# A change to a kernel

A Trainium2 kernel in Tile. Each change is traced through the code before it is run; then its result is given, and at the end why.

## The inputs

From the reference program:

~~~python
D_MODEL = 1024
BATCH = 1
SEQ = 512
DEPTH = 2
N_EVEN = (DEPTH + 1) // 2
N_ODD = DEPTH // 2
EPS = 1e-6
NEG = -1e30
TINY = 1e-30
Q_BLOCK = 128
D_FF = 2816
NUM_BUCKETS = 32
MAX_DISTANCE = 2048
N_BIAS_COLS = 16
MLA_HEADS = 8
MLA_Q_RANK = 256
MLA_KV_RANK = 128
MLA_NOPE = 64
MLA_ROPE = 32
MLA_V = 64
MLA_QK_DIM = MLA_NOPE + MLA_ROPE
ROPE_THETA = 10000.0
DIL_PATTERNS = ((128, 1), (512, 4), (2048, 16))
DIL_HEADS_PER_GROUP = 4
DIL_HEADS = DIL_HEADS_PER_GROUP * len(DIL_PATTERNS)
DIL_HEAD_DIM = 64
DIL_BIAS_COL0 = 0
SWA_HEADS = 8
SWA_KV_HEADS = 2
SWA_HEAD_DIM = 64
SWA_WINDOW = 128
SWA_BIAS_COL0 = 0
NSA_HEADS = 8
NSA_KV_HEADS = 2
NSA_HEAD_DIM = 64
NSA_CMP_LEN = 32
NSA_CMP_STRIDE = 16
NSA_CMP_HIDDEN = 128
NSA_SLC_BLOCK = 64
NSA_TOP_N = 16
NSA_WINDOW = 512
NSA_FORCE = 1e6
NSA_BIAS_COL0 = 8
AB_MLA_COLS = MLA_Q_RANK + MLA_KV_RANK + MLA_ROPE
AB_DIL_COLS = 3 * DIL_HEADS * DIL_HEAD_DIM
AB_IN = AB_MLA_COLS + AB_DIL_COLS
CD_IN = CD_SWA_COLS + CD_NSA_COLS
~~~

The reference program's inputs, by name, type and shape:

~~~text
x: float32 [1, 512, 1024]
rel_bias: float32 [32, 16]
ffn1_norm: float32 [2, 1024]
ffn1_w_gate: float32 [2, 1024, 2816]
ffn1_w_up: float32 [2, 1024, 2816]
ffn1_w_down: float32 [2, 2816, 1024]
mix_norm: float32 [2, 1024]
ffn2_norm: float32 [2, 1024]
ffn2_w_gate: float32 [2, 1024, 2816]
ffn2_w_up: float32 [2, 1024, 2816]
ffn2_w_down: float32 [2, 2816, 1024]
ab_w_in: float32 [1, 1024, 2720]
mla_q_a_norm: float32 [1, 256]
mla_w_q_b: float32 [1, 256, 768]
mla_kv_a_norm: float32 [1, 128]
mla_w_kv_b: float32 [1, 128, 1024]
mla_q_norm: float32 [1, 96]
mla_k_norm: float32 [1, 96]
dil_q_norm: float32 [1, 64]
dil_k_norm: float32 [1, 64]
ab_w_out: float32 [1, 768, 1024]
cd_w_in: float32 [1, 1024, 2072]
swa_q_norm: float32 [1, 64]
swa_k_norm: float32 [1, 64]
swa_sinks: float32 [1, 8]
nsa_q_norm: float32 [1, 64]
nsa_k_norm: float32 [1, 3, 64]
nsa_cmp_pos: float32 [1, 2, 32, 64]
nsa_cmp_w1: float32 [1, 2, 2048, 128]
nsa_cmp_w2: float32 [1, 2, 128, 64]
cd_w_out: float32 [1, 1024, 1024]
~~~

## The kernel

This version passes the check below. Parts that the changes do not touch are left out, as marked.

~~~python
import math
from contextlib import ExitStack, nullcontext
import numpy as np
import concourse.bass as bass
import concourse.tile as tile
from concourse import mybir
F32 = mybir.dt.float32
F32R = mybir.dt.float32r
I32 = mybir.dt.int32
AF = mybir.ActivationFunctionType
OP = mybir.AluOpType
AX = mybir.AxisListType
T = 512
D = 1024
KT = D // 128
FF = 2816
NF = FF // 128
HF = NF // 2
EPS = 1e-6
CONSTS = ("imask", "cs", "rgain", "lgain", "dgain", "mgain", "sgain", "ngain", "sinks", "cpos", "cw2", "cbig", "cok")
NORMS = 6
NB, NCOL = 32, 16
BIG = 1e30
EDGES = list(range(1, 17)) + [math.ceil(16 * 128 ** (k / 16)) for k in range(1, 16)]
FAMS = {"F0": (256, (0, 4), 1, 0, 128, 1),
        "F1": (128, (4, 8), 4, 0, 127, 1),
        "F2": (128, (8, 12), 4, 0, 124, 4),
        "F3": (256, (0, 8), 1, 0, 127, 1),
        "F4": (512, (8, 16), 1, 0, 511, 1)}
UNITS = {"x": 8, "xm": 16, "zz": 4, "z": 17, "o": 8, "qk": 4, "e": 9, "t": 6, "h": 2, "b": 5}
BANKS = {"s": 2, "t": 2, "o": 1, "q": 1, "f": 2}
TERMS = ((0, 0), (1, 0), (0, 1))
THIRDS = (0, 8, 15, 22)
PAIRED = (0, 4, 1, 5, 2, 6, 3, 7)
ORDER0 = """a10 !p0 a00 !h0 !h1 !p1 a11 a01 a20 a12 a02 !h2 s10 !s00 a21 s02 !h3 !s11 !s12 s01 !o0 !o1"""
SCALE_F, SCALE_D, SCALE_T, SCALE_W = "vgvg", "gavv", "ggav", "avgv"
SQUARE = "ggva"
PARTS0 = [1, 0], [3, 4, 5, 2]
ORDER1 = """c q0 C n S0 u0 !v D0 s00 q1 W0 s01 w00 u1 !S1 w01 !D1 W1 s10 !w10 s11 w11"""
PARTS1 = [5, 4], [2, 6], [1, 0, 3, 7]
def nat(x, i):
    return x[:, i * 128:(i + 1) * 128]
def res(x, i):
    return x.rearrange("p (s a) -> p a s", a=4)[:, i, :]
class Trunk:
    def __init__(self, ctx, tc, A):
        self.tc, self.nc, self.A = tc, tc.nc, A
        self.pu = ctx.enter_context(tc.tile_pool(name="pu", bufs=1))
        self.pw = ctx.enter_context(tc.tile_pool(name="pw", bufs=1))
        self.pc = ctx.enter_context(tc.tile_pool(name="pc", bufs=1))
        self.sm = ctx.enter_context(tc.tile_pool(name="sm", bufs=1))
        self.pd = ctx.enter_context(tc.tile_pool(name="pd", bufs=1, space=bass.MemoryType.DRAM))
        self.pp = ctx.enter_context(tc.tile_pool(name="pp", bufs=1, space=bass.MemoryType.PSUM))
        nc, c = self.nc, self.pc
        self.on = {"v": nc.vector, "g": nc.gpsimd}
        self.gn = c.tile([128, NORMS, KT], F32, name="gn")
        nc.sync.dma_start(self.gn, A["gains"])
        self.ones = c.tile([128, 128], F32, name="ones")
        nc.vector.memset(self.ones, 1.0)
        self.onesr = c.tile([128, 128], F32R, name="onesr")
        nc.vector.tensor_copy(self.onesr, self.ones)
    def load_consts(self):
        for n in CONSTS:
            t = self.pc.tile(list(self.A[n].shape), F32, name=n)
            setattr(self, n, t)
            self.nc.sync.dma_start(t, self.A[n])
    def consts(self):
        nc, c = self.nc, self.pc
        self.identr = c.tile([128, 128], F32R, name="identr")
        nc.vector.tensor_copy(self.identr, self.ident)
        for t, v in ((self.dgain, -0.125), (self.mgain, -96 ** -0.5)):
            nc.vector.tensor_scalar(t[:, 0:1], t[:, 0:1], t[:, 1:2], v, OP.mult, OP.mult)
        for t, k in ((self.sgain, 1), (self.ngain, 3)):
            for j in range(1, k + 1):
                nc.vector.tensor_scalar(t[:, j:j + 1], t[:, j:j + 1], t[:, 0:1], -0.125, OP.mult, OP.mult)
        nc.vector.tensor_scalar(self.sinks[:, 1], self.sinks[:, 0], -1.0, None, OP.mult)
    def u(self, tag, name, dt=F32):
        return self.pu.tile([128, 1024 if tag == "zz" else 512], dt, name=name, tag=tag, bufs=UNITS[tag])
    def doubled(self, name):
        t = self.u("zz", name)
        return [t[:, 0:512], t[:, 512:1024]]
    def ps(self, tag, name, dt=F32):
        return self.pp.tile([128, 512], dt, name=name, tag=tag, bufs=BANKS[tag])
    def small(self, shape, name, bufs=2):
        return self.sm.tile(shape, F32, name=name, tag=name, bufs=bufs)
    def mid(self, shape, name):
        return self.sm.tile(shape, F32, name=name, tag="mid", bufs=4)
    def ahead(self, mark):
        return self.tc.high_priority(offset=self.tc.cur_priority - mark)
    def emit(self, order, steps):
        mark = self.mark = self.tc.cur_priority
        for name in order.split():
            step, *args = steps[name.strip("!")[0]], *map(int, name.strip("!")[1:])
            if name[0] == "!":
                with self.ahead(mark):
                    step(*args)
            else:
                step(*args)
    def load(self, src):
        a, b = src.shape[1:]
        raw = self.pw.tile([128, a * b], F32, name="raw", tag="raw", bufs=3)
        self.nc.sync.dma_start(raw, src.rearrange("p a b -> p (a b)"))
        return raw
    def weight_parts(self, n):
        return (self.pw.tile([128, n], F32R, name="w" + t, tag="w" + t, bufs=2) for t in ("hi", "lo"))
    def weight(self, src):
        a, b = src.shape[1:]
        raw = self.load(src)
        hi, lo = self.weight_parts(a * b)
        with self.tc.high_priority(offset=1000):
            self.split(raw, hi, lo)
        return tuple(t.rearrange("p (a b) -> p a b", a=a) for t in (hi, lo))
    def parts(self, src):
        raw, r = self.load(src), []
        n = src.shape[2]
        for i in range(src.shape[1]):
            h, l = (self.u("e", "wp", F32R)[:, :n] for _ in range(2))
            self.split(raw[:, i * n:i * n + n], h, l)
            r.append((h, l))
        return r
    def weights(self, src, per):
        r = []
        for a0 in range(0, src.shape[1], per):
            a1 = min(a0 + per, src.shape[1])
            h, l = self.weight(src[:, a0:a1])
            r += [(h[:, i], l[:, i]) for i in range(a1 - a0)]
        return r
    def mm3(self, p, terms):
        for n, (w, x) in enumerate(terms):
            self.nc.tensor.matmul(p, lhsT=w, rhs=x, start=n == 0, stop=n == len(terms) - 1)
    def split(self, src, hi, lo, scale=None):
        nc = self.nc
        if scale is None:
            nc.scalar.copy(hi, src)
            nc.vector.tensor_tensor(lo, src, hi.bitcast(F32), OP.subtract)
        else:
            nc.scalar.activation(hi, src, AF.Copy, scale=scale)
            nc.vector.scalar_tensor_tensor(lo, src, scale, hi.bitcast(F32), OP.mult, OP.subtract)
    def norm_tile(self, j, d, spill=False, squares=True):
        nc = self.nc
        x = self.x[d]
        if spill:
            nc.sync.dma_start(self.xd[d], x)
        hi, lo = self.u("xm", "xh", F32R), self.u("xm", "xl", F32R)
        self.split(x, hi, lo, self.gn[:, j, d:d + 1])
        self.xg.setdefault(d, (hi, lo))
        if squares:
            self.squares(d)
    def norm_next(self, j, d, paired, spill=False):
        if not paired:
            self.norm_tile(j, d, spill)
            return
        self.squares(d)
        if d >= 4:
            self.norm_pair(j, d - 4)
    def norm_pair(self, j, p):
        nc = self.nc
        n = 14 * p // 2
        tags = (["xm"] * 16 + ["z"] * 12)[n:n + 7]
        g = [self.u("t", "xg") for _ in range(2)]
        for t, d in zip(g, (p, p + 4)):
            nc.scalar.activation(t, self.x[d], AF.Copy, scale=self.gn[:, j, d:d + 1])
        lo, hi = slice(0, 256), slice(256, 512)
        c = [self.u("t", "xc") for _ in range(2)]
        nc.gpsimd.tensor_tensor(c[0][:, lo], g[0][:, hi], g[0][:, lo], OP.subtract)
        nc.vector.tensor_tensor(c[0][:, hi], g[1][:, hi], c[0][:, lo], OP.subtract)
        nc.gpsimd.tensor_tensor(c[1][:, lo], g[1][:, hi], g[0][:, hi], OP.subtract)
        nc.vector.tensor_tensor(c[1][:, hi], g[1][:, lo], c[0][:, hi], OP.subtract)
        b = {}
        for m, (t, names) in enumerate(((g[1], ("21", "22")), (c[0], ("t1", "t2")), (c[1], ("t3", "t4")))):
            h, l = self.u(tags[2 * m], "xh", F32R), self.u(tags[2 * m + 1], "xl", F32R)
            self.split(t, h, l)
            for name, half in zip(names, (lo, hi)):
                b[name] = h[:, half], l[:, half]
        t = self.u(tags[6], "xh", F32R)
        b["11"] = t[:, lo], t[:, hi]
        self.split(g[0][:, lo], *b["11"])
        self.xg.append(b)
    def squares(self, d):
        nc, x = self.nc, self.x[d]
        if d == 0:
            self.sq = self.u("z", "sqa")
            nc.scalar.activation(self.sq, x, AF.Square)
        else:
            t = self.u("z", "sqt")
            nc.scalar.activation(t, x, AF.Square)
            nc.gpsimd.tensor_tensor(self.sq, self.sq, t, OP.add)
    def norm_scale(self, *sels):
        nc = self.nc
        sels = sels or (nat,)
        p, n = self.ps("q", "pss"), 4 * len(sels)
        for k in range(n):
            nc.tensor.matmul(p[:, k:k + 1], lhsT=sels[k // 4](self.sq, k % 4), rhs=self.ones[:, 0:1],
                             start=True, stop=True)
        r = self.small([128, n], "rms%d" % n)
        self.rsq(r, p[:, 0:n], D)
        return r
    def rsq(self, r, ss, n, s=None):
        nc = self.nc
        m = self.small(list(r.shape), "rsm")
        if s is None:
            nc.vector.tensor_scalar(m, ss, 1.0 / n, EPS, OP.mult, OP.add)
            self.rsqrt(r, m)
            return
        by = lambda x: x.rearrange("p (a b) -> p a b", a=4)
        sb = s[:, :, None].to_broadcast([128, 4, r.shape[1] // 4])
        nc.vector.tensor_tensor(by(m), by(ss), sb, OP.mult)
        nc.vector.tensor_tensor(by(m), by(m), sb, OP.mult)
        nc.vector.tensor_scalar(m, m, 1.0 / n, EPS, OP.mult, OP.add)
        self.rsqrt(r, m)
        nc.vector.tensor_tensor(by(r), by(r), sb, OP.mult)
    def rsqrt(self, r, m, t=None):
        nc = self.nc
        t = self.small(list(r.shape), "rst") if t is None else t
        nc.vector.tensor_scalar(r.bitcast(I32), m.bitcast(I32), -0.5, float(0x5F3759DF), OP.mult, OP.add)
        for _ in range(3):
            nc.vector.tensor_tensor(t, r, r, OP.mult)
            nc.vector.scalar_tensor_tensor(t, t, -0.5, m, OP.mult, OP.mult)
            nc.vector.scalar_tensor_tensor(r, t, 1.5, r, OP.add, OP.mult)
    def norm_wide(self):
        nc = self.nc
        h, l = self.u("z", "sqh", F32R), self.u("z", "sql", F32R)
        self.split(self.sq, h, l)
        p = self.ps("q", "pss")
        self.mm3(p, [(self.onesr, h), (self.onesr, l)])
        rb, m, t = (self.u("z", "rb") for _ in range(3))
        nc.vector.tensor_scalar(m, p, 1.0 / D, EPS, OP.mult, OP.add)
        self.rsqrt(rb, m, t)
        return rb
    def norm_narrow(self):
        nc = self.nc
        r = self.norm_scale()
        dg = self.u("z", "dg")
        for i in range(4):
            nc.vector.tensor_scalar(dg[:, i * 128:(i + 1) * 128], self.ident, r[:, i:i + 1], None, OP.mult)
        p = self.ps("q", "prb")
        nc.tensor.matmul(p, lhsT=self.ones, rhs=dg, start=True, stop=True)
        rb = self.u("z", "rb")
        nc.scalar.copy(rb, p)
        return rb
    def ffn(self, li, nj, out=None, setup=None, spill=False, w0=None):
        nc = self.nc
        gu, dn = self.A["gu"][li], self.A["dn"][li]
        xg = self.xg
        self.xg = {}
        atags = ["o"] * 8 + ["e"] * 9 + ["b"] * 3 + ["qk"] * 2
        for half in range(2):
            a = []
            for f in range(half * HF, (half + 1) * HF):
                w = w0 if f == 0 and w0 else self.weights(gu[f], 4)
                ps = self.ps("s", "pg"), self.ps("t", "pu")
                for n, p in enumerate(ps):
                    self.mm3(p, [(w[k][x][:, n * 128:n * 128 + 128], xg[k][y]) for k in range(KT) for x, y in TERMS])
                    if (f, n) == ((1, 0) if w0 else (0, 1)):
                        rb = self.norm_narrow() if w0 else self.norm_wide()
                    if (f, n) == (1, 0):
                        self.gated(a, first, rb, atags)
                if f == 0:
                    first = ps
                    continue
                self.gated(a, ps, rb, atags)
                if setup and f > 1:
                    next(setup, None)
            for d in PAIRED if half else range(KT):
                w = self.weights(dn[d][:, half * HF:half * HF + HF], 6)
                p = self.ps("f", "py")
                self.mm3(p, [(w[f][i], a[f][j]) for f in range(HF) for i, j in TERMS])
                nc.vector.scalar_tensor_tensor(self.x[d], p, 0.5, self.x[d], OP.mult, OP.add)
                if half:
                    if nj is not None:
                        self.norm_next(nj, d, False, spill)
                    if out is not None:
                        nc.sync.dma_start(out[:, d, :], self.x[d])
    def combined(self, src):
        nc = self.nc
        r = [self.load(src[:, 4 * n:4 * n + 4]).rearrange("p (a b) -> p a b", a=4) for n in range(2)]
        g, u = slice(0, 128), slice(128, 256)
        a11, a21, a12, a22 = r[0][:, :, g], r[0][:, :, u], r[1][:, :, g], r[1][:, :, u]
        with self.tc.high_priority(offset=1000):
            s = self.u("zz", "ws").rearrange("p (a b) -> p a b", a=4)
            v = self.u("b", "wv").rearrange("p (a b) -> p a b", a=4)
            s1, s2 = s[:, :, g], s[:, :, u]
            nc.gpsimd.tensor_tensor(s1, a21, a22, OP.add)
            nc.gpsimd.tensor_tensor(s2, s1, a11, OP.subtract)
            nc.gpsimd.tensor_tensor(a21, a11, a21, OP.subtract)
            nc.gpsimd.tensor_tensor(v, a12, s2, OP.subtract)
            w = {}
            for names, t, tags in ((("11", "s3"), r[0], None), (("s1", "s2"), s, "zz"), (("12", "22"), r[1], None),
                                   (("s4",), v, "qk")):
                hl = self.weight_parts(1024) if tags is None else [self.u(tags, "wc", F32R) for _ in range(2)]
                hl = [x.rearrange("p (a b) -> p a b", a=4) for x in hl]
                self.split(t, *hl)
                for name, cs in zip(names, (g, u)):
                    w[name] = [x[:, :, cs] for x in hl]
        return w
    def ffn_combined(self, li, nj, out=None, spill=False, paired=False):
        nc = self.nc
        gu, dn = self.A["gu"][li], self.A["dn"][li]
        xg = self.xg
        self.xg = [] if paired else {}
        atags = ["o"] * 8 + ["e"] * 8
        lo, hi = slice(0, 256), slice(256, 512)
        rb = None
        def product(p, w, x, first, last):
            n = 0
            for k in range(4):
                for i, j in TERMS:
                    nc.tensor.matmul(p, lhsT=w[i][:, k], rhs=xg[k][x][j], start=first and n == 0, stop=last and n == 11,
                                     skip_group_check=True)
                    n += 1
        for f0, f1 in zip(THIRDS, THIRDS[1:]):
            a = []
            for f in range(f0, f1):
                w = self.combined(gu[f])
                p, q = self.ps("s", "pg"), self.ps("t", "pu")
                ap, uu = self.u("b", "ap"), self.u("b", "uu")
                tg, tu = self.u("t", "tg"), self.u("t", "tu")
                product(p[:, lo], w["11"], "11", True, False)
                product(p[:, hi], w["s2"], "t2", False, False)
                product(q[:, lo], w["s1"], "t1", True, False)
                product(q[:, hi], w["22"], "t4", False, True)
                with self.tc.high_priority(offset=2000):
                    nc.scalar.copy(ap[:, lo], p[:, lo])
                    nc.vector.tensor_tensor(uu[:, lo], p[:, hi], ap[:, lo], OP.add)
                    nc.scalar.copy(ap[:, hi], q[:, lo])
                product(p[:, hi], w["s3"], "t3", False, True)
                product(p[:, lo], w["12"], "21", False, True)
                product(q[:, lo], w["s4"], "22", False, True)
                with self.tc.high_priority(offset=2000):
                    nc.vector.tensor_tensor(uu[:, hi], p[:, hi], ap[:, lo], OP.add)
                    nc.vector.tensor_tensor(tu[:, lo], q[:, hi], uu[:, hi], OP.add)
                if rb is None:
                    rb = self.norm_wide()
                with self.tc.high_priority(offset=2000):
                    nc.vector.tensor_tensor(tg[:, hi], q[:, lo], uu[:, lo], OP.add)
                    nc.vector.tensor_tensor(tg[:, lo], p[:, lo], rb[:, lo], OP.mult)
                nc.gpsimd.tensor_tensor(tu[:, hi], uu[:, hi], ap[:, hi], OP.add)
                nc.gpsimd.tensor_tensor(tg[:, hi], tg[:, hi], rb[:, hi], OP.mult)
                nc.gpsimd.tensor_tensor(tu, tu, rb, OP.mult)
                nc.scalar.activation(tg, tg, AF.Silu)
                nc.vector.tensor_tensor(tu, tu, tg, OP.mult)
                n = 2 * len(a)
                ah, al = self.u(atags[n], "ah", F32R), self.u(atags[n + 1], "al", F32R)
                self.split(tu, ah, al)
                a.append((ah, al))
            for d in PAIRED:
                w = self.weights(dn[d][:, f0:f1], 8)
                p = self.ps("f", "py")
                self.mm3(p, [(w[f][i], a[f][j]) for f in range(f1 - f0) for i, j in TERMS])
                nc.vector.scalar_tensor_tensor(self.x[d], p, 0.5, self.x[d], OP.mult, OP.add)
                if f1 == NF:
                    if nj is not None:
                        self.norm_next(nj, d, paired, spill)
                    if out is not None:
                        nc.sync.dma_start(out[:, d, :], self.x[d])
    def gated(self, a, ps, rb, atags):
        nc = self.nc
        tg, tu = self.u("t", "tg"), self.u("t", "tu")
        nc.vector.tensor_tensor(tg, ps[0], rb, OP.mult)
        nc.scalar.activation(tg, tg, AF.Silu)
        nc.vector.tensor_tensor(tu, ps[1], rb, OP.mult)
        nc.vector.tensor_tensor(tu, tu, tg, OP.mult)
        n = 2 * len(a)
        ah, al = self.u(atags[n], "ah", F32R), self.u(atags[n + 1], "al", F32R)
        self.split(tu, ah, al)
        a.append((ah, al))
    def load_x(self):
        nc = self.nc
        self.x, self.xg = [], {}
        self.xd = [self.pd.tile([128, T], F32, name="xd%d" % d, tag="xd%d" % d) for d in range(KT)]
        w, starts = [], [0, 1, 2, 4, 6]
        for d in range(KT):
            if d % 4 == 0:
                raw = self.pw.tile([128, 1024], F32, name="raw", tag="raw", bufs=3)
                parts = raw, *self.weight_parts(1024)
            if d in starts:
                n = min(e for e in starts + [KT] if e > d)
                r, h, l = (t[:, d % 4 * 256:((n - 1) % 4 + 1) * 256] for t in parts)
                nc.sync.dma_start(r, self.A["gu"][0][0][:, d:n].rearrange("p a b -> p (a b)"))
                self.split(r, h, l)
            w.append([t[:, d % 4 * 256:d % 4 * 256 + 256] for t in parts[1:]])
            t = self.u("x", "x")
            nc.sync.dma_start(t, self.A["xT"][:, d, :])
            self.x.append(t)
            self.norm_tile(0, d, squares=False)
        self.ident = self.pc.tile([128, 128], F32, name="ident")
        nc.sync.dma_start(self.ident, self.A["ident"])
        for d in range(KT):
            self.squares(d)
        return w
    def bias_build(self):
        nc = self.nc
        rel = self.pc.tile([NCOL, NB], F32, name="rel")
        nc.sync.dma_start(rel, self.A["rel"])
        self.load_consts()
        yield
        self.consts()
        v = [self.u("z", "v" + n)[:NCOL, :min(c + 127, T)] for n, (c, *_) in FAMS.items()]
        full = v[-1]
        nc.gpsimd.tensor_scalar(rel, rel, -1.0, None, OP.mult)
        nc.gpsimd.tensor_copy(full[:, 496:512], rel[:, 16:32])
        for n in range(16, NB):
            lo, hi = EDGES[n - 1], min(EDGES[n], T) if n < NB - 1 else T
            if lo < hi:
                nc.gpsimd.tensor_copy(full[:, T - hi:T - lo], rel[:, NB - 1 - n:NB - n].to_broadcast([NCOL, hi - lo]))
        for t, (c, _, dist, d0, d1, step) in list(zip(v, FAMS.values()))[:-1]:
            nc.gpsimd.memset(t, BIG)
            nc.gpsimd.tensor_copy(t[:, c - 1 - d1:c - d0:step],
                                  full[:, T - 1 - d1 * dist:T - d0 * dist:step * dist])
        yield
        self.bias, rows = {}, {}
        for (name, (c, cols, *_)), t in zip(FAMS.items(), v):
            n, w, hs = cols[1] - cols[0], t.shape[1], slice(*cols)
            self.bias[name] = self.pd.tile([n, 128, c + 127], F32, name="d" + name, tag="d" + name)
            rows[name] = self.pd.tile([n, c + 127], F32, name="r" + name, tag="r" + name)
            nc.gpsimd.dma_start(rows[name][:, :w], t[hs])
            if w < c + 127:
                nc.gpsimd.dma_start(rows[name][:, w:], v[1][hs, 128:])
        yield
        for name, (c, cols, *_) in FAMS.items():
            for h in range(cols[1] - cols[0]):
                nc.gpsimd.dma_start(self.bias[name][h], rows[name][h:h + 1].to_broadcast([128, c + 127]))
                if h % 2:
                    yield
    def bias_load(self, name, h0, n, dst):
        dr = self.bias[name]
        c = FAMS[name][0]
        m = c + 127
        src = bass.AP(tensor=dr.tensor, offset=dr.offset + h0 * 128 * m + 127,
                      ap=[[m - 1, 128], [128 * m, n], [1, c]])
        with self.tc.high_priority(offset=self.tc.cur_priority - self.mark):
            self.nc.sync.dma_start(dst.rearrange("p (h c) -> p h c", c=c), src)
    def proj(self, src, sel, emit, tags="ff"):
        n = src.shape[2]
        banks = [self.ps(t, "pz") for t in tags]
        if len(banks) == 2:
            ps = [banks[i // 2][:, (i % 2) * 256:(i % 2) * 256 + n] for i in range(4)]
        else:
# ... lines 439 to 441 left out
        for k0 in range(0, KT, per):
            ks = range(k0, min(k0 + per, KT))
            w += [(ks, self.weight(src[:, ks[0]:ks[-1] + 1]))]
        for ks, wt in w:
            for i in range(4):
                for k in ks:
                    for a, b in TERMS:
                        first = k == 0 and a == b and (i % 2 == 0 or len(banks) == 4)
                        self.nc.tensor.matmul(ps[i], lhsT=sel(self.xg[k][b], i), rhs=wt[a][:, k - ks[0]], start=first,
                                              stop=k == KT - 1 and b == 1, skip_group_check=True)
        for i in range(4):
            emit(i, ps[i])
    def head_norm(self, zs, dst=None, r=None):
# ... lines 455 to 458 left out
        r = rf.rearrange("p (a b) -> p a b", a=4)
        for i, z in enumerate(zs):
            t = self.u("h", "sq")
            tv = t[:, :h * w].rearrange("p (a b) -> p a b", a=h)
# ... lines 463 to 467 left out
        self.rsq(rf, rf, w, s)
        for i, z in enumerate(zs):
            if dst is None:
                nc.vector.tensor_tensor(z, z, r[:, i, :, None].to_broadcast([128, h, w]), OP.mult)
            else:
                nc.vector.tensor_tensor(dst[i], z[:, :, None, :].to_broadcast([128, h, 2, w]),
                                        r[:, i, :, None, None].to_broadcast([128, h, 2, w]), OP.mult)
    def transposes(self, p, blocks):
        for o, s in blocks:
            self.turn = self.nc.tensor.transpose(p[:o[0], o[1]:o[1] + 128], s,
                                                 self.identr if s.dtype == F32R else self.ident)
    def copy(self, dst, src, scale=None):
        nc = self.nc
        if scale is None:
            nc.scalar.copy(dst, src)
        else:
            nc.scalar.activation(dst, src, AF.Copy, scale=scale)
    def scores(self, sp, s, nbias, st, ss, init=3e38):
        nc = self.nc
        nc.vector.tensor_tensor_reduce(s, sp, nbias, 1.0, init, OP.add, OP.min, st)
        nc.scalar.activation(s, s, AF.Exp, bias=st, scale=-1.0, accum_out=ss)
    def qk(self, d, q, terms, start, cols):
        for n, (a, b) in enumerate(terms):
            self.nc.tensor.matmul(d, lhsT=a[:, q * 128:(q + 1) * 128], rhs=b[:, cols[0]:cols[1]],
                                  start=start and n == 0, stop=n == len(terms) - 1, skip_group_check=True)
    def full_scores(self, terms, bias):
        st, ss = self.small([128, 4], "st", 4), self.small([128, 4], "ss", 4)
# ... lines 495 to 499 left out
        for i in (3, 2, 0, 1):
            w = max(least, 128 * (i + 1))
            self.qk(dst[i][:, :w], i, terms, i != 1, (0, w))
            for j in ((), (0, 1), (2,), (3,))[i]:
                w = 128 * (j + 1)
                self.scores(dst[j][:, :w], e[j], bias[:, 512 - w:], st[:, j:j + 1], ss[:, j:j + 1])
        return e, ss
    def scale_rows(self, e, w, how):
        nc = self.nc
        if how == "a":
            nc.scalar.activation(e, e, AF.Copy, scale=w)
        else:
            self.on[how].tensor_scalar(e, e, w, 1.0, OP.mult, OP.mult)
    def pt(self, blocks, tag="t"):
        p = self.ps("t", "pt")
        self.transposes(p, [((128, n * 128), v) for n, v in enumerate(blocks)])
        t = self.u(tag, "th")
        n = len(blocks) * 128
        self.copy(t[:, :n], p[:, :n])
        return t
    def pvs(self, heads, first=True, last=True):
        with self.tc.issue_after(self.turn.ins):
            for k, both in enumerate(zip(*heads)):
                for o, v, t in both:
                    self.nc.tensor.matmul(o, lhsT=v, rhs=t, start=first and k == 0,
                                          stop=last and k == len(heads[0]) - 1, skip_group_check=True)
    def full_pv(self, o, v, e, rs):
        for i in range(4):
            self.scale_rows(e[i], rs[:, i:i + 1], SCALE_F[i])
        blk = lambda j, i: e[i][:, j * 128:(j + 1) * 128]
        a = self.pt([blk(0, i) for i in range(4)])
        b = self.pt([blk(1, i) for i in range(1, 4)])
        c = self.pt([blk(2, 2), blk(2, 3), blk(3, 3)])
        return [(o, v[0], a), (o[:, 128:], v[1], b[:, 0:384]), (o[:, 256:], v[2], c[:, 0:256]),
                (o[:, 384:], v[3], c[:, 256:384])]
    def band_pv(self, o, v, e):
        blk = lambda j, i: e[i][:, 128:256] if i == j else e[i][:, 0:128]
        a = self.pt([blk(0, 0), blk(0, 1), blk(1, 1), blk(1, 2)])
        b = self.pt([blk(2, 2), blk(2, 3), blk(3, 3)])
        return [(o[:, 0:256], v[0], a[:, 0:256]), (o[:, 128:384], v[1], a[:, 256:512]),
                (o[:, 256:512], v[2], b[:, 0:256]), (o[:, 384:512], v[3], b[:, 256:384])]
    def band_scores(self, heads, tag="e"):
        half = lambda x, i: x[:, (i % 2) * 256:(i % 2) * 256 + 256]
        es = [[] for _ in heads]
        for n in range(2):
            banks = [self.ps("s", "s0") for _ in heads]
            us = [self.u(tag, "e0") for _ in heads]
            for i in (2 * n, 2 * n + 1):
                k0 = max(i - 1, 0) * 128
                for b, h in zip(banks, heads):
                    w = 256 if i or h[0][0][0].dtype == F32R else 128
                    self.qk(half(b, i)[:, :w], i, h[0], i % 2 == 0, (k0, k0 + w))
            for b, u, h, e in zip(banks, us, heads, es):
                _, bias, st, ss, init = h
                e += [half(u, 0), half(u, 1)]
# ... lines 555 to 560 left out
    def tile_scores(self, heads):
        nc = self.nc
        ps, us = [self.ps("s", "s0") for _ in heads], [self.u("xm", "e0") for _ in heads]
        for i in range(4):
            for p, h in zip(ps, heads):
                self.qk(p[:, i * 128:(i + 1) * 128], i, h[0], i == 0, (i * 128, (i + 1) * 128))
        es = []
        for p, u, (_, bias, st, ss) in zip(ps, us, heads):
            e = [u[:, i * 128:(i + 1) * 128] for i in range(4)]
            for i in range(4):
# ... lines 571 to 574 left out
            uv = u.rearrange("p (i k) -> p i k", i=4)
            nc.gpsimd.tensor_tensor(uv, uv, mx[:, :, None].to_broadcast([128, 4, 128]), OP.add)
            nc.scalar.activation(u, u, AF.Exp, scale=-1.0)
            nc.vector.tensor_reduce(ss, uv, AX.X, OP.add)
            es.append(e)
        return es
    def out_projs(self, name, parts, f, nj):
        for n, ids in enumerate(parts):
            self.out_proj(self.A[name + str(n)], [f[k] for k in ids], nj if n == len(parts) - 1 else None, n == 0)
    def out_proj(self, src, feats, nj, reload=False):
        self.xg = []
        nf = len(feats)
        for d in PAIRED if nj is not None else range(KT):
            w = self.weights(src[d], nf)
            p = self.ps("f", "py")
            self.mm3(p, [(w[f][a], feats[f][b]) for f in range(nf) for a, b in TERMS])
            if reload:
                self.x[d] = self.u("x", "x")
                load = self.nc.sync.dma_start(self.x[d], self.xd[d])
                if self.hold is not None:
                    self.tc.add_manual_dep(load.ins, self.hold.ins.name, mybir.DependencyInfo(
                        mybir.DependencyClass.NoSync, mybir.DependencyReason.SCHED_ONLY), reason="room")
            self.nc.vector.tensor_tensor(self.x[d], p, self.x[d], OP.add)
            if nj is not None:
                self.norm_next(nj, d, True)
    def feature(self, o, tag):
        h, l = self.u(tag, "oh", F32R), self.u(tag, "ol", F32R)
        self.split(o, h, l)
        return h, l
    def mix0(self, nj):
# ... lines 605 to 608 left out
        for n in range(2):
            nc.sync.dma_start(self.perm[n], A["perm"][:, n])
        self.proj(A["abl"], nat, lambda i, p: self.copy(zm[i][:, :416], p), "sstt")
        rr = self.norm_scale(nat, res)
        r = rr[:, 0:4], rr[:, 4:8]
        lat = self.latents(zm, r[0])
        zq, zv, qk = {}, {}, {}
        def queries_keys(g):
            z = zq[g] = [self.u("z", "zqk") for _ in range(4)]
            self.proj(A["abqk%d" % g], res if g else nat, lambda i, p: nc.scalar.copy(z[i], p), "ttff")
            self.head_norm([t.rearrange("p (h e) -> p h e", h=8) for t in z], r=r[g > 0])
        def values(g):
            gs = (1, 2) if g else (0,)
            for k in gs:
                zv[k] = self.doubled("zv")
            def emit(i, p):
                for n, k in enumerate(gs):
                    nc.scalar.activation(two(zv[k], i), p[:, 256 * n:256 * n + 256], AF.Copy, scale=r[g > 0][:, i:i + 1])
            self.proj(A["abv%d" % g], res if g else nat, emit, "ttff" if g else "ff")
        def turned(g):
            for pr in range(2):
                for n in range(2):
                    p, t = self.ps("q", "pt"), self.u("z", "qkt")
                    o = 256 * n + 128 * pr
                    self.transposes(p, [((128, i * 128), zq[g][i][:, o:o + 128]) for i in range(4)])
                    self.copy(t, p, self.dgain[:, 0:1] if n else None)
                    qk[g, pr, n] = t
# ... lines 636 to 643 left out
        self.out_projs("abo", PARTS0, f, nj)
    def dil_scores(self, qk, pr, g, sc):
        if g == 0:
            sc["al"] = self.small([128, 4, 2, 3, 2], "al")
# ... lines 648 to 650 left out
        al, sp = sc["al"], sc["sp"]
        q, k = qk[g, pr, 0], qk[g, pr, 1]
        part = [slice(64 * e, 64 * e + 64) for e in range(2)]
# ... lines 654 to 657 left out
        else:
            n = 2 * (g - 1)
            sc[g] = self.tile_scores([([(q[part[e]], k[part[e]])], b[:, e * 128:e * 128 + 128], sp[:, n + e],
                                       sp[:, 4 + n + e]) for e in range(2)])
    def dil_out(self, zv, pr, sc, out, n):
        dd, wp = self.dil_weights(sc["al"], sc["sp"])
        o = self.ps("o", "po")
# ... lines 665 to 683 left out
        out[n] = self.feature(o, "z")
    def dil_weights(self, al, sp):
        nc = self.nc
        mk = self.imask
# ... lines 688 to 753 left out
    def latent_prep(self, lt, half):
        nc, A = self.nc, self.A
        lat, tab, kr, ssr, rl, _ = lt
        by = lambda x, a, w: x.rearrange("p (a h e) -> p a h e", a=a, e=w)
# ... lines 758 to 763 left out
        def squares(src, scale, dst):
            t = self.u("h", "sq")[:, :src.shape[1]]
            nc.scalar.activation(t, src, AF.Square, scale=scale)
            nc.vector.tensor_reduce(dst, t.rearrange("p (h e) -> p h e", h=4), AX.X, OP.add)
# ... lines 768 to 795 left out
        return q, k, vv
    def latent_pair(self, lt, prep, pr, tag, out, n):
        nc = self.nc
        po, hs = self.ps("o", "po"), []
# ... lines 800 to 816 left out
    def mix1(self, nj):
        nc, A = self.nc, self.A
        gate = self.small([128, 4, 24], "gate", 1)
        two = lambda z: [z[i // 2][:, (i % 2) * 256:(i % 2) * 256 + 256] for i in range(4)]
        def part(n, scaled=False):
            z = two(self.doubled("zp"))
            self.proj(A["cd%d" % n], nat,
                      lambda i, p: nc.scalar.activation(z[i], p, AF.Copy, scale=r[:, i:i + 1] if scaled else 1.0))
            return z
        def heads(z):
            self.head_norm([t.rearrange("p (h e) -> p h e", h=4) for t in z], r=r)
            return z
        zk = two([self.u("z", "zp") for _ in range(2)])
        def emit(i, p):
            nc.scalar.copy(zk[i], p[:, :256])
            nc.vector.tensor_copy(gate[:, i], p[:, 256:280])
# ... lines 833 to 836 left out
        nc.scalar.activation(gate, gate, AF.Exp, scale=-1.0)
# ... lines 838 to 840 left out
        zq, zw, wk, wv, nv, zc, f, S = {}, {}, [], [], [], [], {}, {}
        def compress_in():
            zc.extend(self.u("z", "zc") for _ in range(4))
            self.proj(A["cd0"], nat, lambda i, p: nc.scalar.activation(
                zc[i].rearrange("p (h a e) -> p h a e", h=4, a=2),
                p.rearrange("p (h e) -> p h e", h=4)[:, :, None, :].to_broadcast([128, 4, 2, 64]),
                AF.Copy, scale=r[:, i:i + 1]))
        def sel_in(g):
            st = [self.stack(zq[g][i]) for i in range(4)]
            ks = [self.key_t(nk, 2 * b + g, self.ngain[:, 2 + b:3 + b]) for b in range(2)]
            S["n", g] = ks, [self.stack_t(st, h, "qk") for h in range(4)]
        def win_in(g):
            st = [self.stack(zw[g][i]) for i in range(4)]
            k = self.key_t(wk, g, self.sgain[:, 1:2])
            S["w", g] = k, [self.stack_t(st, h, "z") for h in range(4)]
        def kv():
            wv.extend(part(5, True))
            wk.extend(self.keys([z[:, 0:128] for z in wv], 2))
# ... lines 859 to 872 left out
    def keys(self, zs, h, r=None):
        kd = [self.u("z", "kd") for _ in range(4)]
        self.head_norm([z.rearrange("p (h e) -> p h e", h=h) for z in zs],
                       [t[:, :h * 128].rearrange("p (h a e) -> p h a e", h=h, a=2) for t in kd], r)
        return kd
# ... lines 878 to 950 left out
    def stack(self, z):
        s = self.u("x", "qst", F32R)
        v = s.rearrange("p (h a e) -> p h a e", h=4, a=2)
        self.split(z.rearrange("p (h e) -> p h e", h=4), v[:, :, 0], v[:, :, 1])
        return s
    def stack_t(self, st, h, tag):
        p = self.ps("q", "pqt", F32R)
        self.transposes(p, [((128, i * 128), st[i][:, h * 128:(h + 1) * 128]) for i in range(4)])
        q = self.u(tag, "qst", F32R)
        self.nc.scalar.copy(q, p.bitcast(F32))
        return q
    def key_t(self, kd, n, gain):
        p = self.ps("q", "pkt")
        self.transposes(p, [((128, i * 128), kd[i][:, n * 128:(n + 1) * 128]) for i in range(4)])
        h, l = self.u("z", "kth", F32R), self.u("z", "ktl", F32R)
        self.split(p, h, l, gain)
        return h, l
    def compressed(self, g, qs, gates, cmp):
# ... lines 969 to 989 left out
        return self.pt([e[:, i * 128:(i + 1) * 128] for i in range(4)], "z")
    def selected(self, g, pr, S, zv, gates, cmp, tag, out, n):
        nc = self.nc
        ks, qs = S["n", g]
# ... lines 994 to 1007 left out
        out[n] = self.feature(po, tag)
    def window(self, g, pr, ops, zkv, tag, out, m):
        nc = self.nc
        k, qs = ops
# ... lines 1012 to 1029 left out
        out[m] = self.feature(po, tag)
def pack_ffn(gate, up, down):
    g = gate.reshape(KT, 128, NF, 128).transpose(2, 1, 0, 3)
    u = up.reshape(KT, 128, NF, 128).transpose(2, 1, 0, 3)
    d = down.reshape(NF, 128, KT, 128).transpose(2, 1, 0, 3)
    return np.concatenate([g, u], -1), d
def pack(i):
    A = {}
    A["xT"] = i["x"][0].T.reshape(KT, 128, T).transpose(1, 0, 2)
    gu, dn = [], []
# ... lines 1040 to 1060 left out
    cs = np.stack([np.concatenate([np.cos(ang), np.cos(ang)], 1), np.concatenate([-np.sin(ang), np.sin(ang)], 1)])
# ... lines 1062 to 1078 left out
    A["dgain"] = np.stack([np.tile(i["dil_q_norm"][0], 2), np.tile(i["dil_k_norm"][0], 2)], 1)
# ... lines 1080 to 1083 left out
    sq, sk, sv, nq, kc, vc, ks, vs, kw, vw, ng = (w[:, o[n]:o[n + 1]] for n in range(11))
# ... lines 1085 to 1088 left out
    A["sgain"] = np.stack([np.tile(i[n][0], 2) for n in ("swa_q_norm", "swa_k_norm")], 1)
    A["ngain"] = np.stack([np.tile(v, 2) for v in (i["nsa_q_norm"][0], *i["nsa_k_norm"][0])], 1)
# ... lines 1091 to 1104 left out
def build(tc, A, out):
    with ExitStack() as ctx:
        t = Trunk(ctx, tc, A)
        w0 = t.load_x()
        t.ffn(0, 1, setup=t.bias_build(), spill=True, w0=w0)
        t.mix0(2)
        t.ffn_combined(1, 3, paired=True)
        t.ffn_combined(2, 4, spill=True)
        t.mix1(5)
        t.ffn_combined(3, None, out)
def kernel(**inputs):
# ... lines 1116 to 1119 left out
    A = {k[3:]: nc.dram_tensor(k, v.shape, mybir.dt.from_np(v.dtype), kind="ExternalInput").ap()
         for k, v in arrays.items()}
    out = nc.dram_tensor("out_y", (128, KT, T), F32, kind="ExternalOutput").ap()
# ... lines 1123 to 1128 left out
~~~

## The check

Each version is built for the chip and then run in the instruction-level simulator with its race detector on. The run must end, and the outputs must be finite and agree with the reference within bounds. A version can fail by a data race, a semaphore race, a deadlock, NaN or inf, wrong values, a read of memory that it has not written, or a refusal by the build. The simulator fills memory that was never written with NaN and refuses most reads of bytes that still belong to an earlier tile. Tile gives a tile its slot at its first write; tiles of one tag take their slots in the order in which the code first writes them, while other ready work may be reordered; a deadlock over slots is found when the kernel is built.

## Change 1, to the kernel above

~~~diff
--- before.py
+++ after.py
@@ -27,8 +27,9 @@
         "F2": (128, (8, 12), 4, 0, 124, 4),
         "F3": (256, (0, 8), 1, 0, 127, 1),
         "F4": (512, (8, 16), 1, 0, 511, 1)}
-UNITS = {"x": 8, "xm": 16, "zz": 4, "z": 17, "o": 8, "qk": 4, "e": 9, "t": 6, "h": 2, "b": 5}
+UNITS = {"x": 8, "xm": 16, "zz": 4, "z": 17, "o": 8, "qk": 4, "e": 8, "t": 6, "h": 2, "b": 4}
 BANKS = {"s": 2, "t": 2, "o": 1, "q": 1, "f": 2}
+RAWS = 4
 TERMS = ((0, 0), (1, 0), (0, 1))
 THIRDS = (0, 8, 15, 22)
 PAIRED = (0, 4, 1, 5, 2, 6, 3, 7)
@@ -98,7 +99,7 @@
                 step(*args)
     def load(self, src):
         a, b = src.shape[1:]
-        raw = self.pw.tile([128, a * b], F32, name="raw", tag="raw", bufs=3)
+        raw = self.pw.tile([128, a * b], F32, name="raw", tag="raw", bufs=RAWS)
         self.nc.sync.dma_start(raw, src.rearrange("p a b -> p (a b)"))
         return raw
     def weight_parts(self, n):
@@ -243,7 +244,7 @@
         gu, dn = self.A["gu"][li], self.A["dn"][li]
         xg = self.xg
         self.xg = {}
-        atags = ["o"] * 8 + ["e"] * 9 + ["b"] * 3 + ["qk"] * 2
+        atags = ["o"] * 8 + ["e"] * 8 + ["b"] * 3 + ["qk"] * 3
         for half in range(2):
             a = []
             for f in range(half * HF, (half + 1) * HF):
@@ -271,82 +272,116 @@
                         self.norm_next(nj, d, False, spill)
                     if out is not None:
                         nc.sync.dma_start(out[:, d, :], self.x[d])
-    def combined(self, src):
-        nc = self.nc
+    def then(self, eng, op, *args):
+        e = {"a": self.nc.scalar, "v": self.nc.vector, "g": self.nc.gpsimd}[eng]
+        with self.tc.issue_after(self.last[eng].ins) if eng in self.last else nullcontext():
+            self.last[eng] = getattr(e, op)(*args)
+    def parts_then(self, src, hi, lo):
+        self.then("a", "copy", hi, src)
+        self.then("v", "tensor_tensor", lo, src, hi.bitcast(F32), OP.subtract)
+    def combine(self, src):
         r = [self.load(src[:, 4 * n:4 * n + 4]).rearrange("p (a b) -> p a b", a=4) for n in range(2)]
         g, u = slice(0, 128), slice(128, 256)
         a11, a21, a12, a22 = r[0][:, :, g], r[0][:, :, u], r[1][:, :, g], r[1][:, :, u]
-        with self.tc.high_priority(offset=1000):
-            s = self.u("zz", "ws").rearrange("p (a b) -> p a b", a=4)
-            v = self.u("b", "wv").rearrange("p (a b) -> p a b", a=4)
-            s1, s2 = s[:, :, g], s[:, :, u]
-            nc.gpsimd.tensor_tensor(s1, a21, a22, OP.add)
-            nc.gpsimd.tensor_tensor(s2, s1, a11, OP.subtract)
-            nc.gpsimd.tensor_tensor(a21, a11, a21, OP.subtract)
-            nc.gpsimd.tensor_tensor(v, a12, s2, OP.subtract)
-            w = {}
-            for names, t, tags in ((("11", "s3"), r[0], None), (("s1", "s2"), s, "zz"), (("12", "22"), r[1], None),
-                                   (("s4",), v, "qk")):
-                hl = self.weight_parts(1024) if tags is None else [self.u(tags, "wc", F32R) for _ in range(2)]
-                hl = [x.rearrange("p (a b) -> p a b", a=4) for x in hl]
-                self.split(t, *hl)
-                for name, cs in zip(names, (g, u)):
-                    w[name] = [x[:, :, cs] for x in hl]
-        return w
+        s = self.u("zz", "ws").rearrange("p (a b) -> p a b", a=4)
+        v = self.u("h", "wv").rearrange("p (a b) -> p a b", a=4)
+        s1, s2 = s[:, :, g], s[:, :, u]
+        self.then("g", "tensor_tensor", s1, a21, a22, OP.add)
+        self.then("g", "tensor_tensor", a21, a11, a21, OP.subtract)
+        self.then("g", "tensor_tensor", s2, s1, a11, OP.subtract)
+        self.then("g", "tensor_tensor", v, a12, s2, OP.subtract)
+        return (("11", "s3"), r[0], None), (("s1", "s2"), s, "zz"), (("12", "22"), r[1], None), (("s4",), v, "qk")
+    def part(self, w, names, t, tag):
+        hl = [self.u(tag, "wc", F32R) for _ in range(2)] if tag else self.weight_parts(1024)
+        hl = [x.rearrange("p (a b) -> p a b", a=4) for x in hl]
+        self.parts_then(t, *hl)
+        for name, cs in zip(names, (slice(0, 128), slice(128, 256))):
+            w[name] = [x[:, :, cs] for x in hl]
     def ffn_combined(self, li, nj, out=None, spill=False, paired=False):
         nc = self.nc
         gu, dn = self.A["gu"][li], self.A["dn"][li]
         xg = self.xg
         self.xg = [] if paired else {}
+        self.last = {}
         atags = ["o"] * 8 + ["e"] * 8
         lo, hi = slice(0, 256), slice(256, 512)
-        rb = None
-        def product(p, w, x, first, last):
-            n = 0
-            for k in range(4):
-                for i, j in TERMS:
-                    nc.tensor.matmul(p, lhsT=w[i][:, k], rhs=xg[k][x][j], start=first and n == 0, stop=last and n == 11,
-                                     skip_group_check=True)
-                    n += 1
+        rb, then = None, self.then
+        def product(p, w, x, first, last, ks=range(4)):
+            for k in ks:
+                for n, (i, j) in enumerate(TERMS):
+                    nc.tensor.matmul(p, lhsT=w[i][:, k], rhs=xg[k][x][j], start=first and k == n == 0,
+                                     stop=last and (k, n) == (3, 2), skip_group_check=True)
+        def gate(part):
+            tg, tu = late
+            if part == 0:
+                then("a", "activation", tg, tg, AF.Silu)
+                then("v", "tensor_tensor", tu, tu, tg, OP.mult)
+            else:
+                n = 2 * len(a)
+                a.append((self.u(atags[n], "ah", F32R), self.u(atags[n + 1], "al", F32R)))
+                self.parts_then(tu, *a[-1])
+        c = {0: self.combine(gu[0])}
         for f0, f1 in zip(THIRDS, THIRDS[1:]):
-            a = []
+            a, wn = [], {}
+            with self.tc.high_priority(offset=1000):
+                for t in c[f0]:
+                    self.part(wn, *t)
+                c[f0 + 1] = self.combine(gu[f0 + 1])
             for f in range(f0, f1):
-                w = self.combined(gu[f])
-                p, q = self.ps("s", "pg"), self.ps("t", "pu")
+                w, wn = wn, {}
+                p, q, r = self.ps("s", "pg"), self.ps("t", "pu"), self.ps("f", "pr")
                 ap, uu = self.u("b", "ap"), self.u("b", "uu")
                 tg, tu = self.u("t", "tg"), self.u("t", "tu")
-                product(p[:, lo], w["11"], "11", True, False)
-                product(p[:, hi], w["s2"], "t2", False, False)
-                product(q[:, lo], w["s1"], "t1", True, False)
-                product(q[:, hi], w["22"], "t4", False, True)
+                early = [(p[:, lo], w["11"], "11", True, False), (q[:, lo], w["s3"], "t3", True, True),
+                         (r[:, lo], w["s1"], "t1", True, False)]
+                by = 1 if f < 2 else 4
+                for k in range(0, 4, by):
+                    for e in early:
+                        product(*e, range(k, k + by))
+                more = f < f1 - 1
                 with self.tc.high_priority(offset=2000):
-                    nc.scalar.copy(ap[:, lo], p[:, lo])
-                    nc.vector.tensor_tensor(uu[:, lo], p[:, hi], ap[:, lo], OP.add)
-                    nc.scalar.copy(ap[:, hi], q[:, lo])
-                product(p[:, hi], w["s3"], "t3", False, True)
+                    then("a", "copy", ap[:, lo], p[:, lo])
+                    then("a", "copy", tg[:, lo], q[:, lo])
+                    if more:
+                        self.part(wn, *c[f + 1][0])
+                    then("a", "copy", ap[:, hi], r[:, lo])
+                    if more:
+                        self.part(wn, *c[f + 1][3])
+                    if f > f0:
+                        gate(0)
                 product(p[:, lo], w["12"], "21", False, True)
-                product(q[:, lo], w["s4"], "22", False, True)
+                product(q[:, lo], w["s2"], "t2", False, True)
                 with self.tc.high_priority(offset=2000):
-                    nc.vector.tensor_tensor(uu[:, hi], p[:, hi], ap[:, lo], OP.add)
-                    nc.vector.tensor_tensor(tu[:, lo], q[:, hi], uu[:, hi], OP.add)
+                    then("v", "tensor_tensor", uu[:, hi], q[:, lo], ap[:, lo], OP.add)
+                    then("g", "tensor_tensor", uu[:, lo], uu[:, hi], tg[:, lo], OP.subtract)
+                    then("g", "tensor_tensor", tu[:, hi], uu[:, hi], ap[:, hi], OP.add)
+                    if f > f0:
+                        gate(1)
+                    if more:
+                        self.part(wn, *c[f + 1][1])
+                        if f + 2 < NF:
+                            c[f + 2] = self.combine(gu[f + 2])
+                product(r[:, hi], w["22"], "t4", False, True)
+                product(r[:, lo], w["s4"], "22", False, True)
                 if rb is None:
                     rb = self.norm_wide()
                 with self.tc.high_priority(offset=2000):
-                    nc.vector.tensor_tensor(tg[:, hi], q[:, lo], uu[:, lo], OP.add)
-                    nc.vector.tensor_tensor(tg[:, lo], p[:, lo], rb[:, lo], OP.mult)
-                nc.gpsimd.tensor_tensor(tu[:, hi], uu[:, hi], ap[:, hi], OP.add)
-                nc.gpsimd.tensor_tensor(tg[:, hi], tg[:, hi], rb[:, hi], OP.mult)
-                nc.gpsimd.tensor_tensor(tu, tu, rb, OP.mult)
-                nc.scalar.activation(tg, tg, AF.Silu)
-                nc.vector.tensor_tensor(tu, tu, tg, OP.mult)
-                n = 2 * len(a)
-                ah, al = self.u(atags[n], "ah", F32R), self.u(atags[n + 1], "al", F32R)
-                self.split(tu, ah, al)
-                a.append((ah, al))
+                    if more:
+                        self.part(wn, *c[f + 1][2])
+                    then("v", "tensor_tensor", tu[:, lo], r[:, hi], uu[:, hi], OP.add)
+                    then("g", "tensor_tensor", tu, tu, rb, OP.mult)
+                    then("v", "tensor_tensor", tg[:, hi], r[:, lo], uu[:, lo], OP.add)
+                    then("v", "tensor_tensor", tg[:, hi], tg[:, hi], rb[:, hi], OP.mult)
+                    then("v", "tensor_tensor", tg[:, lo], p[:, lo], rb[:, lo], OP.mult)
+                    late = tg, tu
+                    if not more:
+                        gate(0)
+                        gate(1)
+            self.last = {}
             for d in PAIRED:
-                w = self.weights(dn[d][:, f0:f1], 8)
+                wd = self.weights(dn[d][:, f0:f1], 8)
                 p = self.ps("f", "py")
-                self.mm3(p, [(w[f][i], a[f][j]) for f in range(f1 - f0) for i, j in TERMS])
+                self.mm3(p, [(wd[f][i], a[f][j]) for f in range(f1 - f0) for i, j in TERMS])
                 nc.vector.scalar_tensor_tensor(self.x[d], p, 0.5, self.x[d], OP.mult, OP.add)
                 if f1 == NF:
                     if nj is not None:
@@ -371,7 +406,7 @@
         w, starts = [], [0, 1, 2, 4, 6]
         for d in range(KT):
             if d % 4 == 0:
-                raw = self.pw.tile([128, 1024], F32, name="raw", tag="raw", bufs=3)
+                raw = self.pw.tile([128, 1024], F32, name="raw", tag="raw", bufs=RAWS)
                 parts = raw, *self.weight_parts(1024)
             if d in starts:
                 n = min(e for e in starts + [KT] if e > d)
~~~

### Trace

1. Hunks in order.
 - UNITS: `"e"` 9 to 8, `"b"` 5 to 4; `RAWS = 4`.
 - `load`, `load_x`: tag `raw` goes from 3 to 4 slots.
 - `ffn`: `atags` becomes 8 `o`, 8 `e`, 3 `b`, 3 `qk`.
 - `combined` becomes `combine` and `part`; `wv` moves from tag `b` to `h`; `then` and `parts_then` chain ACT, DVE and Pool operations with `issue_after`.
 - `ffn_combined`: a third PSUM tile `r` in tag `f`, reordered products, gating delayed by one `f`, weights prepared one `f` ahead.

2. Space. A `raw` slot is 1024 fp32, 4096 B per partition. One `e` slot and one `b` slot are 2048 B each, so the sum is 4096 - 2048 - 2048 = 0 B. PSUM tags still total 2+2+1+1+2 = 8 banks. No growth.

3. `ffn` tags. `HF` = 11, so `n + 1` reaches 21; the list has 8+8+3+3 = 22 entries. `b` uses 3 of 4, `qk` 3 of 4, `e` 8 of 8. The second half writes its `a` only after the first half's `mm3` readers in code. Whether the mixers need nine `e` or five `b` tiles together lies partly in left-out lines (`full_scores`, `selected`, `window`, `latent_pair`, `compress`); no guess is made. The printed old uses explain the old counts: nine `e` in `atags`, and five `b` as one `wv` plus two pairs of `ap`/`uu`.

4. Algebra of `combine`. s1 = a21+a22, then a21 := a11-a21, then s2 = s1-a11, v = a12-s2. Moving the in-place write before s2 is suspicious: does s2 read a21? It reads s1 and a11 only, and `s1` was computed from the old a21 first. Values are the same as before.

5. Algebra of the products. Old: U2 = P1 + s2t2, U3 = U2 + s3t3, tu lo = U3 + 22·t4, tu hi = U3 + s1t1, tg hi = s1t1 + s4·22 + U2, tg lo = P1 + 12·21. New: `tg[:, lo]` holds s3t3; q becomes s3t3+s2t2; `uu[:, hi]` = q + ap lo = U3; `uu[:, lo]` = `uu[:, hi]` - `tg[:, lo]` = U2; the rest agrees term by term. `tg[:, lo]` is overwritten by `p[:, lo]*rb` only after that subtraction in code, and Tile tracks the WAR. The subtraction costs only fp32 rounding.

6. Accumulation bits. In p, q and r the first write is a `start` at k = n = 0, and `first and k == n == 0` holds once also when `by` is 1 and ranges are single k (f = 0, 1). `product(r[:, hi], w["22"], "t4", False, True)` has no start: are its bits clear? The Trainium skill's PSUM page says that a starting matmul clears the whole 2 KiB bank on its quadrants, so r hi overwrites. Could r hi slip before the start of r lo? The copy `ap[:, hi], r[:, lo]` stands between them in code, on the same bank, and bank-level dependencies order start, copy, then r hi. For q, `stop=True` after s3 and then s2 with no start: the same page says the last flag has no observable effect and behaves as 0x0, so s2 adds. Group checks are skipped by `skip_group_check=True`. The mid-group read of q is allowed when synchronised.

7. Loop indices. Thirds are 0-8, 8-15, 15-22. At f0 = 0: parts of `c[0]`, `combine(1)`. f = 0: parts of `c[1]`, `combine(2)`. f = 6: parts of `c[7]`, `combine(8)`. f = 7: `more` false, nothing prepared. At f0 = 8: `c[8]` exists, `combine(9)`. f = 13 makes `c[15]`; f = 19 makes `c[21]`; f = 20 stops since 22 < 22 is false. Every key is written before it is read, and `wn` receives all four parts of f+1 before the swap.

8. Gate. At f > f0, `gate(0)` and `gate(1)` use `late` of f-1; the last f also gates itself. Thus `a` has 8, 7, 7 entries, indices to 15, and `atags` has 16. The closure reads the rebound `a`. Down products follow the last gate.

9. Slots: the suspicion is a cycle through the chained engines. Take the code order and ask whether every new tile finds a slot freed by earlier code.
 - `raw` 4: at f = 6, `c[7]` has r[1] still to be split when `combine(8)` loads two; at most 4. In the down phase `c[8]` holds 2, leaving 2 for `wd`; slots come from a free pool, so a long-lived pair does not block them.
 - `whi`/`wlo` 2: `c[f + 1][0]` is split after the early products, the last readers of 11/s3; `c[f + 1][2]` after 12 and 22. Both free in time.
 - `zz` 4: wc(f) two, ws(f+1) one; wc(f+1) hi takes the fourth, lo waits for s1/s2's last reader, s2, which is earlier in code. ws(f+2) takes the other.
 - `qk` 4: s4 of f (2) and of f+1 (2).
 - `h` 2: wv(f+2) is written after wv(f+1) is split.
 - `t` 6: tg, tu of f and f-1, four.
 - `b` 4: two pairs.
 - PSUM `s`, `t`, `f`: one each per f, last read by that f's DVE operations; `py` takes `f` after the last r.
 Since tiles of one tag are written in code order and each chain follows code order, the earliest unissued instruction can always go. No cycle.

10. Chains. `self.last[eng].ins` is used on results of `copy`, `activation`, `tensor_tensor`; printed code uses `.ins` on transpose and DMA results, so the form exists. Edges are same-engine and forward. `self.last = {}` before the down phase drops the chain but not Tile's data dependencies.

11. Operand legality. Pool operations in the changed hunks read `uu`, `tg`, `ap`, `tu`, `rb`, raw and `ws`: all SBUF. DVE operations with q, r, p take one PSUM input each. PSUM reads are by ACT and DVE only. Matmul operands remain F32R from `parts_then`, the same two operations as `split`.

12. First reads. `rb` is made by `norm_wide` in f = 0 before its first use in `tu, tu, rb`. `tu` hi is written by Pool and lo by DVE before the full multiply. `tg` both halves are written before Silu in the next f. No unwritten bytes.

13. Weighing. No fault is found in the printed lines. The riskiest new access is the s2 accumulation into `q[:, lo]` after its `stop` and mid-read; it is closed by the bank dependency on the `tg[:, lo]` copy and by the bits that s3's start and writes left set. The residual doubt is the smaller `e` and `b` counts in left-out mixer lines. Forecast: it should pass.

Verdict before the run: it passes the check (chance of passing: 82 in 100).

### Result

The version passed the check. It also gave the right result on a Trainium2 chip.

## Why change 1 passed

A near version deadlocked:

~~~text
DeadlockException: Deadlock detected!
Tile ah_926 (needed by I-928, InstTensorCopy from kernel.py::135) is waiting for a slot of tag 'e' of pool 'pu' (bufs=8); all of that tag's slots are held by ah_616, ah_704, ah_778, ah_852, al_617, al_705, al_779, al_853.
Tile whi_1176 (needed by I-1178, InstTensorCopy from kernel.py::135) is waiting for a slot of tag 'whi' (without tag= or offset=, a tile's tag is its name) of pool 'pw' (bufs=2); all of that tag's slots are held by whi_1088, whi_1135.
[cut]
~~~

From that version to this one (the hunks that bear on the fault; 3 others are left out):

~~~diff
--- before.py
+++ after.py
@@ -245,5 +245,5 @@
         xg = self.xg
         self.xg = {}
-        atags = ["o"] * 8 + ["e"] * 9 + ["b"] * 3 + ["qk"] * 2
+        atags = ["o"] * 8 + ["e"] * 8 + ["b"] * 3 + ["qk"] * 3
         for half in range(2):
             a = []
~~~

The easiest place to break was slot counting in `ffn`, which the rewrite of `ffn_combined` does not otherwise need. `UNITS` cuts `"e"` from 9 to 8. All 11 `ah`/`al` pairs of a half stay live until the `dn` products, so each entry of `atags` needs its own slot. The line that keeps this right is `atags = ["o"] * 8 + ["e"] * 8 + ["b"] * 3 + ["qk"] * 3`: 22 entries with at most 8 `e`, 3 of 4 `b` and 3 of 4 `qk`.

The near version still had `["e"] * 9` with 8 slots. Indices 8 to 15 are four pairs, which matches the message's holders: four `ah` and four `al`. Index 16, the ninth pair's `ah`, is `ah_926`. It finds no slot, and the eight are released only by `dn` products that also need the ninth pair. `whi_1176` is likely a follow-on: weights queue behind the blocked half.

The old kernel was protected by `"e": 9`. The rule, that same-tag tiles share `bufs` slots, comes from the message and `UNITS`. The near version's three other hunks are not printed, so nothing is said here of how its `ffn_combined` differed; the printed part of the message names only tags `e` and `whi`.

The trace in hindsight. Step 3 decided it: it counted the new `atags` to 22 entries and set `e` 8 of 8, `b` 3 of 4 and `qk` 3 of 4 against `UNITS`. Step 9 adds sound counts for `ffn_combined`.

Step 13 ranks "the s2 accumulation into `q[:, lo]`" as riskiest, while the near version's run points to the `e` count, which step 3 had already closed.

Steps 3 and 13 left open whether left-out mixer lines need nine `e` or five `b` tiles; the build and both runs settle that they do not deadlock. Step 2's `raw` slot size rests partly on left-out shapes. The chip result also agrees with step 6 on adding after `stop` and overwriting in `r[:, hi]`.

To carry over. When a change lowers a tag's slot count, recount every list that hands out that tag, including in functions the change is not about, against how many of those tiles stay live together.
